# A change to a kernel

A Trainium2 kernel in raw Bass for eight cores. Each change is traced through the code before it is run; then its result is given, and at the end why.

## The inputs

From the reference program:

~~~python
D_MODEL = 1024
BATCH = 8
SEQ = 2048
DEPTH = 1
CHUNK = 64
SSD_HEADS = 16
SSD_HEAD_DIM = 64
SSD_INNER = SSD_HEADS * SSD_HEAD_DIM
SSD_GROUPS = 2
SSD_STATE = 128
SSD_CONV = 4
SSD_SCAN_CHUNK = CHUNK
CONV_DIM = SSD_INNER + 2 * SSD_GROUPS * SSD_STATE
SB_HEADS = 16
SB_HEAD_DIM = 64
SB_INNER = SB_HEADS * SB_HEAD_DIM
SB_BLOCK = 128
N_BRANCH = 2
IN_SIZES = (SSD_INNER, CONV_DIM, SSD_HEADS, SB_INNER, SB_INNER, SB_INNER, SB_INNER, N_BRANCH * D_MODEL)
IN_COLS = sum(IN_SIZES)
EPS = 1e-6
def setup_inputs(seed: int = 0) -> dict:
    key = jax.random.key(seed)
    ks = jax.random.split(key, 16)
    f32 = jnp.float32
    x = jax.random.normal(ks[0], (BATCH, SEQ, D_MODEL), f32)
    norm_pre = 1.0 + 0.05 * jax.random.normal(ks[1], (DEPTH, D_MODEL), f32)
    w_in = jax.random.normal(ks[2], (DEPTH, D_MODEL, IN_COLS), f32) * D_MODEL ** -0.5
    b_gate = 0.02 * jax.random.normal(ks[3], (DEPTH, N_BRANCH * D_MODEL), f32)
    conv_w = jax.random.normal(ks[4], (DEPTH, SSD_CONV, CONV_DIM), f32) * SSD_CONV ** -0.5
    conv_b = 0.02 * jax.random.normal(ks[5], (DEPTH, CONV_DIM), f32)
    u = jax.random.uniform(ks[6], (DEPTH, SSD_HEADS), f32)
    dt0 = jnp.exp(u * (math.log(0.1) - math.log(0.001)) + math.log(0.001))
    dt_bias = dt0 + jnp.log(-jnp.expm1(-dt0))
    a_log = jnp.log(jax.random.uniform(ks[7], (DEPTH, SSD_HEADS), f32, 1.0, 16.0))
    d_skip = 1.0 + 0.05 * jax.random.normal(ks[8], (DEPTH, SSD_HEADS), f32)
    ssd_norm = 1.0 + 0.05 * jax.random.normal(ks[9], (DEPTH, SSD_INNER), f32)
    w_ssd_proj = jax.random.normal(ks[10], (DEPTH, SSD_INNER, D_MODEL), f32) * SSD_INNER ** -0.5
    w_sb_proj = jax.random.normal(ks[11], (DEPTH, SB_INNER, D_MODEL), f32) * SB_INNER ** -0.5
    w_out = jax.random.normal(ks[12], (DEPTH, D_MODEL, D_MODEL), f32) * D_MODEL ** -0.5
    norm_post = 1.0 + 0.05 * jax.random.normal(ks[13], (DEPTH, D_MODEL), f32)
    return {"x": x, "norm_pre": norm_pre, "w_in": w_in, "b_gate": b_gate,
            "conv_w": conv_w, "conv_b": conv_b, "dt_bias": dt_bias, "a_log": a_log,
            "d_skip": d_skip, "ssd_norm": ssd_norm, "w_ssd_proj": w_ssd_proj,
            "w_sb_proj": w_sb_proj, "w_out": w_out, "norm_post": norm_post}
~~~

## The kernel

This version passes the check below. Parts that the changes do not touch are left out, as marked.

~~~python
import numpy as np
import concourse.bass as bass
import concourse.mybir as mybir
from concourse.bass_utils import run_bass_kernel_spmd
F32 = mybir.dt.float32
BF16 = mybir.dt.bfloat16
AF = mybir.ActivationFunctionType
ALU = mybir.AluOpType
L = 2048
D = 1024
NT = 16
EPS = 1e-6
C_ZSSD, C_XBC, C_DT, C_Q, C_K, C_V, C_ZSB, C_G = 0, 1024, 2560, 2576, 3600, 4624, 5648, 6672
NCONST = 6
(CI_ID, CI_LE, CI_GT, CI_ONES, CI_NEGGE, CI_MASKM) = range(6)
NXB = 8
NSLOT = 20
NWT = 6
NSZ = 20
GS = [slice(0, 512), slice(512, 1024)]
def make_consts():
    a = np.arange(128)
    ident = (a[:, None] == a[None, :]).astype(np.float32)
    le = (a[:, None] <= a[None, :]).astype(np.float32)
    gt = (a[:, None] > a[None, :]).astype(np.float32)
    ones = np.ones((128, 128), np.float32)
    negge = -(a[:, None] >= a[None, :]).astype(np.float32)
    maskm = np.where(a[:, None] >= a[None, :], 0.0, 3.0e38).astype(np.float32)
    return np.concatenate([ident, le, gt, ones, negge, maskm], axis=1)
def make_fold():
    k, c, j = np.arange(128)[:, None, None], np.arange(16)[None, :, None], np.arange(32)[None, None, :]
    f = (j < c) | ((j == c) & (k == 127))
    return f.astype(np.float32).reshape(128, 512)
class Sig:
    def __init__(self, nc, name, table):
        self.h = nc.alloc_semaphore(name)
        self.known = table.get(name, {})
        self.made = {}
        self.n = 0
    def up(self, key, by=1):
        self.n += by
        self.made[key] = self.n
        return self.h, by
    def at(self, key):
        return self.h, (self.known[key] if self.known else 1)
class Emptied:
    def __init__(self, a, v):
        self.a, self.v = a, v
    def at(self, key):
        return self.a.at(key) if key in self.a.known else self.v.at(key)
class Lane:
    def __init__(self, e):
        self.e = e
        self.passed = {}
    def wait_ge(self, h, v):
        if self.passed.get(id(h), 0) < v:
            self.passed[id(h)] = v
            self.e.wait_ge(h, v)
class Unit:
    def __init__(self, kind, m, x, g, kd):
        self.kind, self.m, self.x, self.g, self.kd = kind, m, x, g, kd
        self.n = 16 if kind == "v" else 8
        self.cost = 256 if kind == "v" else 512
        self.bank = None
        self.closes = False
        self.key = ("u", kind, x, g, kd)
class Step:
    def __init__(self):
        self.ph, self.first, self.grp = 0, False, []
        self.drain, self.micro_a, self.micro_f = [], [], []
        self.bg_a, self.bg_c, self.bg_f = [], [], []
        self.need_qk, self.need_post = {}, {}
        self.mask_a, self.mask_b, self.mask_e = [], [], []
        self.posts, self.folds = [], []
        self.zload = []
def plan_items():
    items = []
    for qt in range(4):
        items += [("qk", 2 * qt), ("v", qt), ("qk", 2 * qt + 1)]
    return items
def plan_attention():
    P = Step()
    items = plan_items()
    units = []
    for m, (kind, x) in enumerate(items):
        if kind == "v":
            us = [Unit("v", m, x, t, 0) for t in range(NT - 2, -1, -2)]
        else:
            us = [Unit("qk", m, x, g, kd) for g in (3, 2, 1, 0) for kd in range(2)]
        us[-1].closes = True
        units += us
    order = []
    for qt in range(4):
        order += [2 * qt] * 16 + [2 * qt + 1] * 8
    zunits = [Unit("z", u, j, g, 0) for u, (j, g) in enumerate([(j, g) for g in (2, 3) for j in range(4)])]
    done = {}
    free = [5, 6, 7]
    pos = dict(u=0, c=0, z=0, zc=0, credit=0, z0=False, z1=False)
    bank = {}
    def one(seq, u, c):
        if c == 0:
            u.bank = free.pop(0)
        if seq and seq[-1][0] is u:
            seq[-1] = (u, seq[-1][1], c + 1)
        else:
            seq.append((u, c, c + 1))
        if c + 1 == u.n:
            free.append(u.bank)
    def bg_one(seq):
        u = units[pos["u"]]
        one(seq, u, pos["c"])
        pos["c"] += 1
        if pos["c"] == u.n:
            done[(u.kind, u.x, u.g, u.kd)] = 1
            pos["u"] += 1
            pos["c"] = 0
        return u.cost
    def bg_step(seq, cur, budget):
        pos["credit"] += budget
        while pos["credit"] > 0:
            k = pos["u"]
            if k == len(units) and cur == 7 and pos["z0"]:
                if pos["z"] == len(zunits):
                    pos["credit"] = 0
                    return
                u = zunits[pos["z"]]
                one(seq, u, pos["zc"])
                pos["zc"] += 1
                if pos["zc"] == u.n:
                    pos["z"] += 1
                    pos["zc"] = 0
                pos["credit"] -= u.cost
                continue
            if not (pos["c"] or (k < len(units) and order[k] < cur + 2)):
                pos["credit"] = 0
                return
            pos["credit"] -= bg_one(seq)
    def need(seq, key):
        while key not in done:
            bg_one(seq)
    P.pre, P.pre2 = [], []
    need(P.pre, ("qk", 0, 0, 1))
    need(P.pre, ("v", 0, 8, 0))
    need(P.pre2, ("v", 0, 4, 0))
    def ssd_lists(c):
        pre = [[("sub", c, 0)], [("sub", c, 1)], [("lim", c, 0)], [("lim", c, 1)]]
        sp = [[("scores", c, 0)], [("mscf", c, 0)], [("yoff", c, 0)], [("yoffm", c, 0)], [("yoff", c, 1), ("xwf", c, 0)],
              [("yoffm", c, 1)], [("yinit", c, 0)], [("state", c, 0)], [("statea", c, 0)], [("state", c, 1), ("yinit", c, 1)],
              [("statea", c, 1)], [("yadd", c, 0)], [("yadd", c, 1), ("nextload", c, 0)]]
        if c == 0:
            sp = [[], [], [], [], [], [], [], [("scores", 0, 0)], [("mscf", 0, 0)], [("xwf", 0, 0)], [("yinit", 0, 0)],
                  [("state", 0, 0)], [("statea", 0, 0)], [("state", 0, 1), ("yinit", 0, 1)], [("statea", 0, 1)],
                  [("nextload", 0, 0)]] + pre
        else:
            sp = [[("ev", c - 1, 0)]] + sp + pre
        ex = [[], [("expo", c, 0)], [("expo", c, 1), ("attn", c, 0)], [("attn", c, 1), ("diag", c, 0)],
              [("diaga", c, 0), ("diag", c, 1)], [("diaga", c, 1), ("gate", c, 0), ("nextseg", c, 0)],
              [("sq", c, 0), ("gate", c, 1), ("prevb", c, 0)], [("sq", c, 1), ("prevb", c, 1)],
              [("norm", c, 0), ("norm", c, 1)], [("tr", c, 0)]]
        return sp, ex
    takes = {"scores": "sc", "yoff": "yo", "state": "st", "diag": "dg", "tr": "tr"}
    gives = {"mscf": "sc", "yoffm": "yo", "statea": "st", "diaga": "dg", "ev": "tr"}
    def idle(n, c):
        return (n in ("yoff", "yoffm", "yadd") and c == 0) or (n in ("xwf", "state", "statea", "prevb", "nextload", "nextseg") and c == NT - 1)
    def run_micro(seq, m):
        used = False
        for n, c, g in m:
            if idle(n, c):
                continue
            if n in takes:
                bank[(takes[n], c, g)] = free.pop(0)
                used = True
            if n in gives:
                free.append(bank[(gives[n], c, g)])
            seq.append((n, c, g))
        return used
    tasks, groups = [], []
    for hp in range(8):
        for Qs in ((3, 0), (2, 1)):
            blocks = []
            base = 0
            for u, Q in enumerate(Qs):
                nblk = 4 * Q + 4
                for idx in range(nblk):
                    c = nblk - 1 - idx
                    i = c - 4 * Q
                    blocks.append(dict(hp=hp, Q=Q, u=u, idx=idx, c=c, i=i, q0=max(i, 0) * 128, slot=base + c, n_blocks=nblk,
                                       part=int(nblk > 8 and c < 8), closes=c == 0 or (nblk > 8 and c == 8)))
                base += nblk
            for ph in range(2):
                tl = [dict(T, ph=ph) for T in blocks]
                tasks += tl
                st_ = 2 if ph else 1
                for k_ in range(0, len(tl), st_):
                    groups.append(tl[k_:k_ + st_])
    slot_prev, wt_prev = {}, {}
    for n, T in enumerate(tasks):
        T["n"] = n
    for n, T in enumerate(tasks):
        if T["ph"] == 0:
            T["over"] = slot_prev.get(T["slot"])
        else:
            T["src"] = next(X for X in tasks[n - 1::-1] if X["ph"] == 0 and X["slot"] == T["slot"])
            slot_prev[T["slot"]] = T
            T["wt_over"] = wt_prev.get(n % NWT)
            wt_prev[n % NWT] = T
    P.tasks = tasks
    late, queue, unfolded = [], [], []
    lists = [ssd_lists(c) for c in range(NT)]
    def masks(seq):
        for T in late:
            T["age"] += 1
        while late and late[0]["age"] >= 2 - late[0]["ph"]:
            seq.append(late.pop(0))
    def folds(seq, n, atleast):
        ready = [T for T in unfolded if T["n"] <= n - (3 if T["i"] >= 0 else 2)]
        if len(ready) < atleast and not any(T["closes"] for T in ready):
            return
        for T in ready:
            unfolded.remove(T)
            seq.append(T)
    def room(T, folding, m):
        w = 512 - T["q0"]
        cols = 3 * w - 60
        if folding:
            cols -= 240 + sum(min(280, 532 - X["q0"]) for X in folding)
        for n, c, g in m:
            cols -= {"scores": 280, "yoff": 530, "state": 530, "diag": 600, "tr": 1100}.get(n, 0) if not idle(n, c) else 0
        return cols
    P.steps = []
    ex = []
    for gi in range(len(groups) + 2):
        S = Step()
        P.steps.append(S)
        grp = groups[gi] if gi < len(groups) else []
        prv = groups[gi - 1] if 0 < gi <= len(groups) else []
        ph = grp[0]["ph"] if grp else 0
        first = bool(grp) and (not prv or prv[0]["ph"] != ph)
        S.ph, S.first, S.grp = ph, first, grp
        if first:
            if ph == 0:
                sp, ex = lists.pop(0)
                queue += sp
            else:
                while queue:
                    run_micro(S.drain, queue.pop(0))
                if not lists:
                    ex = ex[1:] + [[("ev", NT - 1, 0)]]
                queue += ex
        if ph == 0:
            for T in grp:
                S.need_qk[T["n"]] = []
                need(S.need_qk[T["n"]], ("qk", T["hp"], T["Q"], 1))
                need(S.need_qk[T["n"]], ("qk", T["hp"], T["c"] // 4, 1))
                folds(S.folds, T["n"], 4)
                unfolded.append(T)
        while first and ph == 1 and late:
            S.mask_a.append(late.pop(0))
        if ph == 1:
            used = run_micro(S.micro_a, queue.pop(0)) if queue else False
            if prv[0]["idx"] == 0 and not prv[0]["u"]:
                bg_step(S.bg_a, grp[0]["hp"], 5 * 512)
            elif first:
                pass
            elif not used:
                bg_step(S.bg_a, grp[0]["hp"], 1024 if grp[1]["q0"] >= 256 or grp[0]["q0"] >= 256 else 512)
        for T in (groups[gi - 2] if gi >= 2 else []):
            if T["ph"] == 1:
                S.posts.append(T)
                S.need_post[T["n"]] = []
                need(S.need_post[T["n"]], ("v", T["hp"] // 2, T["c"] - T["c"] % 2, 0))
        if ph == 1:
            masks(S.mask_b)
            if first:
                S.folds += unfolded
                unfolded.clear()
            for k, T in enumerate(grp):
                S.need_qk[T["n"]] = []
                need(S.need_qk[T["n"]], ("qk", T["hp"], T["Q"], 1))
                need(S.need_qk[T["n"]], ("qk", T["hp"], T["c"] // 4, 1))
                if k == 0 and first:
                    bg_step(S.bg_c, T["hp"], 512)
        if not pos["z0"] and pos["u"] >= len(units) - 16 and not (pos["u"] == len(units) - 16 and pos["c"]):
            pos["z0"] = True
            S.zload.append(0)
        if not pos["z1"] and pos["u"] == len(units):
            pos["z1"] = True
            S.zload.append(1)
        if ph == 0:
            masks(S.mask_e)
        for T in grp:
            T["age"] = 0
            late.append(T)
        if grp and ph == 0:
            m = queue.pop(0) if queue else []
            bg_step(S.bg_f, grp[0]["hp"], room(grp[0], S.folds, m) + (512 if first else 0))
            run_micro(S.micro_f, m)
    P.tail_micro, P.tail_bg = [], []
    while queue:
        run_micro(P.tail_micro, queue.pop(0))
    while pos["z"] < len(zunits):
        u = zunits[pos["z"]]
        one(P.tail_bg, u, pos["zc"])
        pos["zc"] += 1
        if pos["zc"] == u.n:
            pos["z"] += 1
            pos["zc"] = 0
    P.bank, P.units, P.zunits, P.items = bank, units, zunits, items
    P.ends = {}
    for T in tasks:
        P.ends[(T["hp"], T["ph"])] = T["n"]
    P.after_item = {}
    for u in units:
        if u.closes:
            P.after_item[u.m] = u.key
    return P
def plan_front():
    F = Step()
    zt = list(range(NT))
    F.z_at = {}
    for t in range(-1, NT):
        F.z_at[t] = [zt.pop(0) for _ in range(2 if 3 <= t < 5 else 1 if t >= 5 else 0)]
    F.z_rest = zt
    first9 = [(b, g) for b in range(3) for g in range(3)]
    F.proj_at = {}
    for t in range(-1, NT):
        F.proj_at[t] = [first9.pop(0) for _ in range(2 if t >= 13 else 0)]
    F.proj_rest = first9
    zq = [(t, 1) for t in range(NT)]
    F.zq = {}
    for i in range(12):
        F.zq[(i, "a")] = [zq.pop(0) for _ in range(3 if i >= 10 else 0)]
        F.zq[(i, "b")] = [zq.pop(0) for _ in range(1 if 3 <= i + 2 < 12 else 0)]
        F.zq[(i, "c")] = [zq.pop(0) for _ in range(1 if i == 0 else 0)]
    turn = []
    for t in range(-1, NT):
        turn += [(x, 0) for x in F.z_at[t]]
    turn += [(x, 0) for x in F.z_rest]
    for i in range(12):
        for w in "abc":
            turn += F.zq[(i, w)]
    F.z_turn = {z: n for n, z in enumerate(turn)}
    return F
def plan_merge():
    M = Step()
    zunits = [(j, g) for g in (2, 3) for j in range(4)]
    M.zrest = [(0, j, g) for g in (0, 1) for j in range(4)] + [(1, j, g) for g in range(4) for j in range(4)]
    free = list(range(NSZ))
    gq = [[], [], [], []]
    M.place, M.over, M.gates_at, M.raw_at, M.gates_d0 = {}, {}, {}, {}, {}
    user = {}
    def silu(hp, g):
        k = free.pop(0)
        M.place[(hp, g)] = k
        M.over[(hp, g)] = user.get(k)
        gq[g].append((k, hp))
    def gate(g, seq):
        k, hp = gq[g].pop(0)
        user[k] = (hp, g)
        free.append(k)
        seq.append((hp, g))
    nraw = 0
    for n, (i2, j, g) in enumerate(M.zrest):
        silu(4 * i2 + j, g)
        M.gates_at[n] = []
        for g_ in (0, 1):
            while len(gq[g_]) > 2:
                gate(g_, M.gates_at[n])
        M.raw_at[n] = None
        if n >= 8 and nraw < 8:
            j, g = zunits[nraw]
            silu(j, g)
            M.raw_at[n] = (nraw, j, g)
            nraw += 1
    for g in range(4):
        M.gates_d0[g] = []
        while gq[g]:
            gate(g, M.gates_d0[g])
    return M
def program(nc, table):
    def din(name, shape):
        return nc.dram_tensor(name, list(shape), F32, kind="ExternalInput").ap()
    x_d = din("x", [L, D])
    w_in = din("w_in", [D, 8720])
    wssd_d = din("w_ssd_proj", [D, D])
    wsb_d = din("w_sb_proj", [D, D])
    wout_d = din("w_out", [D, D])
    cst_d = din("cst", [128, NCONST * 128])
    npre_d = din("npre_pc", [128, 8])
    npost_d = din("npost_bc", [128, D])
    ssdn_d = din("ssdn_bc", [128, D])
    bgate_d = din("bgate_pc", [128, 16])
    convw_d = din("convw_pc", [128, 48])
    convb_d = din("convb_pc", [128, 12])
    hv_d = din("headvec_bc", [128, 48])
    fold_d = din("fold", [128, 512])
    y_d = nc.dram_tensor("y", [L, D], F32, kind="ExternalOutput").ap()
    cs_dr = nc.dram_tensor("cs_rows", [256, 128], F32).ap()
    sz_dr = nc.dram_tensor("sz_rows", [L, 1024], BF16).ap()
    xs_dr = nc.dram_tensor("xs_rows", [L, 1024], BF16).ap()
    bt_dr = nc.dram_tensor("bt_rows", [L, 256], BF16).ap()
    bc_dr = nc.dram_tensor("bc_feat", [4, 128, L], BF16).ap()
    yn_dr = nc.dram_tensor("yn_feat", [NT, 128, 1024], BF16).ap()
    og_dr = nc.dram_tensor("og_feat", [8, 128, L], BF16).ap()
    w_in_v = w_in.rearrange("(c p) e -> p c e", p=128)
    wssd_v = wssd_d.rearrange("(c p) e -> p c e", p=128)
    wsb_v = wsb_d.rearrange("(c p) e -> p c e", p=128)
    wout_v = wout_d.rearrange("(c p) e -> p c e", p=128)
    F, P, M = plan_front(), plan_attention(), plan_merge()
    bank_of = P.bank
    def sb(name, shape, dt=F32):
        return nc.alloc_sbuf_tensor(name, list(shape), dt)
    cf = sb("cf", [128, NCONST * 128], F32)
    cb = sb("cb", [128, NCONST * 128], BF16)
    def CF(i):
        return cf[:, i * 128:(i + 1) * 128]
    def CB(i):
        return cb[:, i * 128:(i + 1) * 128]
    npre = sb("npre", [128, 8])
    bgate = sb("bgate", [128, 16])
    convw = sb("convw", [128, 48])
    convb = sb("convb", [128, 12])
    hv = sb("hv", [128, 48])
    hT = sb("hT", [128, 8, L], BF16)
    psall = nc.alloc_psum_tensor("ps", [128, 8, 512], F32)
    ps = [psall[:, i, :] for i in range(8)]
    def psbf(i):
        return ps[i].bitcast(BF16)
    wst = [sb("wst%d" % i, [128, 8, 512], BF16) for i in range(2)]
    mhalf = sb("mhalf", [128, 2])
    m0 = (nc.sbuf_base, nc.sbuf_top)
    qT, kT, vtok = [], [], []
    for i in range(2):
        qT.append(sb("qT%d" % i, [128, L], BF16))
        kT.append(sb("kT%d" % i, [128, L], BF16))
        vtok.append(sb("vtok%d" % i, [128, NT, 256], BF16))
    dkeep = sb("dkeep", [128, 2, NT, 16])
    exa = sb("exa", [128, 3, NT, 16])
    fold = sb("fold_c", [128, 16, 32], BF16)
    zraw = [qT[0][:, 1024 * a:1024 * a + 1024].bitcast(F32) for a in range(2)]
    zraw += [kT[0][:, 1024 * a:1024 * a + 1024].bitcast(F32) for a in range(2)]
    zraw += [vtok[0][:, 4 * a:4 * a + 4, :].bitcast(F32).rearrange("p a b -> p (a b)") for a in range(4)]
    mC = (nc.sbuf_base, nc.sbuf_top)
    region = sb("region", [128, 4 * D])
    dts = region[:, 0:1792].rearrange("p (k t h) -> p k t h", k=7, t=NT)
    csT = region[:, 2560:2816].rearrange("p (k l) -> p k l", k=2)
    aneg = region[:, 2816:2832]
    xmore = sb("xmore", [128, (NXB - 4) * D])
    xbuf = [region[:, i * D:(i + 1) * D] for i in range(4)] + [xmore[:, i * D:(i + 1) * D] for i in range(NXB - 4)]
    hb = [sb("hb%d" % i, [128, D], BF16) for i in range(2)]
    junk = sb("junk", [128, D], BF16)
    stat = sb("stat", [128, 2 * NT])
    wz = sb("wz", [128, 8, 1040], BF16)
    xraw = [sb("xraw%d" % i, [128, 3 + L]) for i in range(3)]
    acc = [sb("acc%d" % i, [128, L]) for i in range(2)]
    xcT = [sb("xcT%d" % i, [128, L], BF16) for i in range(2)]
    zst = [sb("zst%d" % i, [128, 512], BF16) for i in range(4)]
    xst = [sb("xst%d" % i, [128, 8, 128], BF16) for i in range(4)]
    nc.sbuf_base, nc.sbuf_top = mC
    ssdn = sb("ssdn", [128, D])
    spt = sb("spt", [128, NSLOT, 2, 512], BF16)
    carry = [sb("carry%d" % i, [128, 256], BF16) for i in range(3)]
    wtb = [sb("wtb%d" % i, [128, 2, 512], BF16) for i in range(NWT)]
    ogst = [sb("ogst%d" % i, [128, 512], BF16) for i in range(2)]
    sz = [sb("sz%d" % i, [128, 1024], BF16) for i in range(2)]
    xsc = [sb("xsc%d" % i, [128, 1024], BF16) for i in range(2)]
    bct = [sb("bct%d" % i, [128, 4, 128], BF16) for i in range(2)]
    btk = [sb("btk%d" % i, [128, 256], BF16) for i in range(2)]
    seg = sb("seg", [128, 16, 128])
    xw = sb("xw", [128, 1024], BF16)
    msc = sb("msc", [128, 256])
    attnT = sb("attnT", [128, 16, 128], BF16)
    yA = sb("yA", [128, 1024])
    yB = sb("yB", [128, 1024])
    gn = sb("gn", [128, 1024], BF16)
    ynst = sb("ynst", [128, 1024], BF16)
    prev = sb("prev", [128, 1024])
    prevbf = sb("prevbf", [128, 1024], BF16)
    sst = sb("sst", [128, 8])
    nc.sbuf_base, nc.sbuf_top = m0
    mergedT = sb("mergedT", [128, 8, L], BF16)
    wA = sb("wA", [128, 8, 1024], BF16)
    wB = sb("wB", [128, 8, 1024], BF16)
    ynT = sb("ynT", [128, NT, 1024], BF16)
    ogG = sb("ogG", [128, 4, 8, 512], BF16)
    szt = [sb("szt%d" % i, [128, 512], BF16)[:] for i in range(4)]
    szt += [mergedT[:, 4 + i // 4, (i % 4) * 512:(i % 4) * 512 + 512] for i in range(16)]
    npost = sb("npost", [128, D])
    fin = sb("fin", [128, D])
    st2 = sb("st2", [128, 4 * NT])
    gs = [sb("gs%d" % i, [128, 512]) for i in range(2)]
    tt = [sb("tt%d" % i, [128, 512]) for i in range(2)]
    gjunk = wB[:, 0:2, 512:1024]
    xr = []
    for t in range(NT):
        g_, j_ = t // 4, t % 4
        if j_ < 2:
            xr.append(ynT[:, 4 * g_ + 2 * j_:4 * g_ + 2 * j_ + 2, :].bitcast(F32).rearrange("p a b -> p (a b)"))
        else:
            xr.append(ogG[:, g_, 4 * (j_ - 2):4 * (j_ - 2) + 4, :].bitcast(F32).rearrange("p a b -> p (a b)"))
    sigs = []
    def sig(name):
        sigs.append((name, Sig(nc, name, table)))
        return sigs[-1][1]
    filled = [sig("filled%d" % i) for i in range(8)]
# ... lines 506 to 539 left out
    def z_place(t, hf):
        n = F.z_turn[(t, hf)]
        return 6 + n % 2, n % 4
    def item_w(m):
        i_, h_ = 1 - (m % 4) // 2, m % 2
        return i_, h_, wst[i_][:, :, h_ * 256:(h_ + 1) * 256]
    def proj_bank(cbk, g):
        return 2 + (cbk * 4 + g) % 4
    def heads(ap):
        return ap.rearrange("p (h d) -> p h d", h=8)
    def carry_of(T):
        return 2 * T["part"] if T["n_blocks"] > 8 else 1
    def sp_ap(T):
        return spt[:, T["slot"], :, T["q0"]:512]
    def tensor(e):
        pe = Lane(e)
        held = {}
        def take(b, key):
            if b in held:
                pe.wait_ge(*emptied[b].at(held[b]))
            held[b] = key
        def proj_g(cbk, g):
            b, key = proj_bank(cbk, g), ("xp", cbk, g)
            take(b, key)
            pe.wait_ge(*d_wst[(cbk // 4) % 2][0].at(("xw", cbk // 4)))
            for t in range(4 * g, 4 * g + 4):
                pe.wait_ge(*emptied[t % 2].at(("hT", t)))
            wt, coff = wst[(cbk // 4) % 2], (cbk % 4) * 128
            for c in range(8):
                ins = e.matmul(ps[b][:], lhsT=wt[:, c, coff:coff + 128], rhs=hT[:, c, g * 512:(g + 1) * 512],
                               start=(c == 0), stop=(c == 7))
            ins.then_inc(*filled[b].up(key))
# ... lines 572 to 584 left out
        def trans(cbk):
            if not 0 <= cbk < 10:
                return
            src = xcT[cbk % 2]
            pe.wait_ge(*silued.at(cbk))
            for half_ in range(2):
                take(half_, ("t", cbk))
                for i in range(8):
                    t = half_ * 8 + i
                    ins = e.transpose(out=psbf(half_)[:, i * 128:(i + 1) * 128], in_=src[:, t * 128:(t + 1) * 128],
                                      identity=CB(CI_ID))
                ins.then_inc(*filled[half_].up(("t", cbk)))
# ... lines 597 to 643 left out
        for i in range(12):
# ... lines 645 to 666 left out
            if i == 4:
                pe.wait_ge(*d_cf.at(0))
                pe.wait_ge(*dt_dve.at("a"))
                for k_, ci in enumerate((CI_LE, CI_GT, CI_ONES)):
                    b, off = 6 + k_ // 2, (k_ % 2) * 256
                    if off == 0:
# ... lines 673 to 726 left out
        def slot_wait(T):
            n = T["n"]
            if n >= 2:
                pe.wait_ge(*weighed.at(n - 2))
        def qk(T, opens):
            hp, q0, c, Q = T["hp"], T["q0"], T["c"], T["Q"]
            par, b0 = hp % 2, 2 * (T["n"] % 2)
            bg(S.need_qk[T["n"]])
# ... lines 735 to 738 left out
            for a_ in range(2):
                pr = slice(64 * a_, 64 * a_ + 64)
                ins = e.matmul(ps[b0 + a_][:, q0:512], lhsT=kT[par][pr, c * 128:(c + 1) * 128],
                               rhs=qT[par][pr, Q * 512 + q0:(Q + 1) * 512], start=opens,
                               stop=T["ph"] == 0 or not opens, skip_group_check=True)
            if T["ph"] == 0 or not opens:
                ins.then_inc(*logits.up(T["n"]))
        def cum(T, opens):
            q0 = T["q0"]
            b0 = 2 * (T["n"] % 2)
            sap = sp_ap(T)
            X = T["src"]
# ... lines 751 to 756 left out
            for a_ in range(2):
                ins = e.matmul(ps[b0 + a_][:, q0:512], lhsT=CB(CI_NEGGE), rhs=sap[:, a_, :], start=opens, stop=not opens,
                               skip_group_check=True)
            if not opens:
                ins.then_inc(*logits.up(T["n"]))
        def fold_sums(T):
            hp, Q, c, q0 = T["hp"], T["Q"], T["c"], T["q0"]
            if T["idx"] == 0:
                take(4, ("fold", hp, Q))
# ... lines 766 to 771 left out
            for half_ in range(2):
                lo, hi = max(q0, 256 * half_), 256 * half_ + 256
                if lo >= hi:
                    continue
# ... lines 776 to 783 left out
        for S in P.steps:
            ssd(S.drain)
            if S.ph == 0:
                for T in S.grp:
                    qk(T, True)
                for T in S.folds:
                    fold_sums(T)
            ssd(S.micro_a)
            bg(S.bg_a)
            for T in S.posts:
                hp, q0, c, Q, idx = T["hp"], T["q0"], T["c"], T["Q"], T["idx"]
                qt, j = hp // 2, hp % 2
                bg(S.need_post[T["n"]])
                u = unit_at[("v", qt, c - c % 2, 0)]
                pe.wait_ge(*emptied[u.bank].at(u.key))
# ... lines 799 to 801 left out
                if T["i"] >= 0:
                    pe.wait_ge(*masked.at(T["n"]))
                w_ = wtb[T["n"] % NWT]
                for a_ in range(2):
                    ins = e.matmul(ps[4][64 * a_:64 * a_ + 64, q0:512],
                                   lhsT=vtok[qt % 2][:, c, j * 128 + 64 * a_:j * 128 + 64 * a_ + 64], rhs=w_[:, a_, q0:512],
                                   start=(idx == 0), stop=(c == 0), skip_group_check=True)
                if c == 0:
# ... lines 810 to 812 left out
            if S.ph == 1:
                A_, B_ = S.grp
# ... lines 815 to 817 left out
                qk(B_, True)
                for T in S.folds:
                    fold_sums(T)
                cum(B_, False)
            bg(S.bg_f)
            ssd(S.micro_f)
        ssd(P.tail_micro)
# ... lines 825 to 838 left out
        for n in range(4):
            zsb_mm(n)
        for n in range(len(M.zrest) - 4):
            zsb_mm(n + 4)
        for d in range(8):
# ... lines 844 to 882 left out
    def d_gate(d):
        return (d + 1) % 2
    def scalar(e):
        act = Lane(e)
        def square(t):
            act.wait_ge(*d_x[t % NXB].at(t))
            if t:
                act.wait_ge(*squared.at(t - 1))
            e.activation(out=junk[:], in_=xbuf[t % NXB], func=AF.Square, scale=1.0 / 32.0,
                         accum_out=stat[:, 2 * t:2 * t + 1]).then_inc(*squared.up(t))
        def z_out(t, hf):
            b, k_ = z_place(t, hf)
            act.wait_ge(*filled[b].at(("z", t, hf)))
            if F.z_turn[(t, hf)] >= 4:
                act.wait_ge(*d_zst[k_].at(F.z_turn[(t, hf)] - 4))
            e.activation(out=zst[k_][:], in_=ps[b][:], func=AF.Silu).then_inc(*emptied[b].a.up(("z", t, hf)))
        def evac(cbk, g):
            b = proj_bank(cbk, g)
            act.wait_ge(*filled[b].at(("xp", cbk, g)))
            if cbk >= 3:
                act.wait_ge(*tapped.at((cbk - 3, 0)))
            e.activation(out=xraw[cbk % 3][:, 3 + g * 512:3 + (g + 1) * 512], in_=ps[b][:], func=AF.Copy).then_inc(
                *emptied[b].a.up(("xp", cbk, g)))
        def ident(cbk):
            for g in range(4):
                act.wait_ge(*emptied[proj_bank(cbk, g)].at(("xp", cbk, g)))
            act.wait_ge(*padded.at(cbk % 3))
            act.wait_ge(*d_convw.at(0))
            act.wait_ge(*d_convb.at(0))
            if cbk >= 2:
                act.wait_ge(*silued.at(cbk - 2))
            e.activation(out=acc[cbk % 2][:], in_=xraw[cbk % 3][:, 3:3 + L], func=AF.Identity,
                         scale=convw[:, cbk * 4 + 3:cbk * 4 + 4], bias=convb[:, cbk:cbk + 1]).then_inc(*tap0.up(cbk))
        def silu(cbk):
            act.wait_ge(*tapped.at((cbk, 0)))
            if 2 <= cbk < 12 and cbk - 2 < 10:
                act.wait_ge(*filled[1].at(("t", cbk - 2)))
            if cbk >= 10:
                act.wait_ge(*d_bc[cbk % 2].at(cbk - 2))
            e.activation(out=xcT[cbk % 2][:], in_=acc[cbk % 2][:], func=AF.Silu).then_inc(*silued.up(cbk))
# ... lines 923 to 982 left out
        def ssd(seq):
            for name, c, g in seq:
                if name == "expo":
                    sg = seg[:, g * 8:(g + 1) * 8, :]
                    act.wait_ge(*seg_dve.at(("lim", c, g)))
                    e.activation(out=sg, in_=sg, func=AF.Exp).then_inc(*seg_act.up((c, g)))
        for S in P.steps:
            ssd(S.drain)
            ssd(S.micro_a)
            for T in S.grp:
                n, q0 = T["n"], T["q0"]
                b0 = 2 * (n % 2)
                act.wait_ge(*logits.at(n))
                if T["ph"] == 0:
                    dst, fn, over = sp_ap(T), AF.Softplus, T["over"]
                    if over is not None:
                        act.wait_ge(*logits.at(over["n"]))
                else:
                    dst, fn, over = wtb[n % NWT][:, :, q0:512], AF.Exp, T["wt_over"]
                    if over is not None:
                        if over["c"] == 0:
                            act.wait_ge(*filled[4].at(("pv", over["hp"], over["Q"])))
                        else:
                            act.wait_ge(*valued.at(over["n"]))
                e.activation(out=dst, in_=psall[:, b0:b0 + 2, q0:512], func=fn).then_inc(*weighed.up(n))
            ssd(S.micro_f)
        ssd(P.tail_micro)
        attention_over(act)
        for n in range(len(M.zrest)):
            i2, j, g = M.zrest[n]
            k, over = M.place[(4 * i2 + j, g)], M.over[(4 * i2 + j, g)]
# ... lines 1014 to 1042 left out
    def front_over(l):
        l.wait_ge(*filled[z_place(15, 1)[0]].at(("z", 15, 1)))
        l.wait_ge(*silued.at(11))
        l.wait_ge(*tapped.at((11, 0)))
        for k_ in range(4):
            l.wait_ge(*d_zst[k_].at(28 + k_))
            l.wait_ge(*d_xst[k_].at((9 if k_ >= 2 else 8, k_ % 2)))
        for k_ in range(2):
            l.wait_ge(*d_bc[k_].at(10 + k_))
        l.wait_ge(*d_cs.at(0))
# ... lines 1053 to 1065 left out
    def vector(e):
        dve = Lane(e)
        def evac(cbk, g):
            b = proj_bank(cbk, g)
            dve.wait_ge(*filled[b].at(("xp", cbk, g)))
            e.tensor_copy(out=xraw[cbk % 3][:, 3 + g * 512:3 + (g + 1) * 512], in_=ps[b][:]).then_inc(
                *emptied[b].v.up(("xp", cbk, g)))
# ... lines 1073 to 1282 left out
        def mask(seq):
            for T in seq:
                if T["i"] < 0:
                    continue
                n = T["n"]
                dst = sp_ap(T) if T["ph"] == 0 else wtb[n % NWT][:, :, T["q0"]:512]
                dve.wait_ge(*weighed.at(n))
                e.tensor_tensor(out=dst[:, :, 0:128], in0=dst[:, :, 0:128],
                                in1=CB(CI_MASKM).unsqueeze(1).to_broadcast([128, 2, 128]), op=ALU.min).then_inc(*masked.up(n))
        def folded(seq):
            for T in seq:
                if T["closes"]:
                    hp, Q, k = T["hp"], T["Q"], carry_of(T)
                    dve.wait_ge(*filled[4].at(("fold", hp, Q, T["c"])))
                    if (hp, Q) not in ((0, 3), (0, 0)):
                        dve.wait_ge(*d_carry[k].at(carry_before(hp, Q) + (3,)))
                    ins = e.tensor_copy(out=carry[k][:], in_=ps[4][:, 0:256])
                    if T["c"]:
                        ins.then_inc(*part_out.up((hp, Q)))
                    else:
                        ins.then_inc(*emptied[4].v.up(("fold", hp, Q)))
        for S in P.steps:
            ssd(S.drain)
            if S.ph == 0:
                for T in S.grp:
                    bg(S.need_qk[T["n"]])
                folded(S.folds)
            mask(S.mask_a)
            ssd(S.micro_a)
            bg(S.bg_a)
            if S.ph == 1:
                bg(S.need_qk[S.grp[0]["n"]])
                bg(S.bg_c)
                bg(S.need_qk[S.grp[1]["n"]])
                folded(S.folds)
            for T in S.posts:
                bg(S.need_post[T["n"]])
                if T["c"] == 0:
                    hp, Q = T["hp"], T["Q"]
# ... lines 1322 to 1327 left out
            mask(S.mask_e)
            bg(S.bg_f)
            ssd(S.micro_f)
        ssd(P.tail_micro)
        bg(P.tail_bg)
        attention_over(dve)
        zn = {(4 * i2 + j, g): n for n, (i2, j, g) in enumerate(M.zrest)}
        def gates(seq):
            for hp, g in seq:
                dve.wait_ge(*d_ogl[g].at(0))
                if (hp, g) in zn:
                    n = zn[(hp, g)]
                    dve.wait_ge(*emptied[n % 4].at(("zs", n)))
                else:
                    dve.wait_ge(*raw_silu.at((hp, g)))
                e.tensor_tensor(out=ogG[:, g, hp, :], in0=ogG[:, g, hp, :], in1=szt[M.place[(hp, g)]], op=ALU.mult).then_inc(
                    *og_gated.up((hp, g)))
        for n in range(len(M.zrest)):
            gates(M.gates_at[n])
        for d in range(8):
# ... lines 1348 to 1377 left out
    def carry_before(hp, Q):
        return {3: (hp - 1, 2), 0: (hp - 1, 1), 2: (hp, 3), 1: (hp, 0)}[Q]
    def og_before(hp, Q):
        return {3: (hp - 1, 1), 0: (hp - 1, 2), 2: (hp, 0), 1: (hp, 3)}[Q]
    def gpsimd(e):
        pool = Lane(e)
        def rstd(t):
            ss, rs = stat[:, 2 * t:2 * t + 1], stat[:, 2 * t + 1:2 * t + 2]
            pool.wait_ge(*squared.at(t))
            e.tensor_scalar(out=ss, in0=ss, scalar1=EPS, scalar2=None, op0=ALU.add).then_inc(*rstd_ready.up((t, 0)))
            pool.wait_ge(*rstd_ready.at((t, 0)))
            pool.wait_ge(*half.at(0))
            e.tensor_tensor(out=rs, in0=ss, in1=mhalf[:, 0:1], op=ALU.pow).then_inc(*rstd_ready.up((t, 1)))
        def item_load(m):
            if m >= len(P.items):
                return
            i_, h_, wt = item_w(m)
# ... lines 1395 to 1438 left out
        def loads(seq):
            for u, c0, c1 in seq:
                if c1 == u.n and u.closes:
                    item_load(u.m + 4)
        def ssd(seq):
            for name, c, g in seq:
                if name == "sq":
                    pool.wait_ge(*y_sq.at((c, g)))
                    if c > 0:
                        pool.wait_ge(*normed.at((c - 1, g)))
                    e.tensor_scalar(out=sst[:, 2 + g:3 + g], in0=sst[:, g:g + 1], scalar1=1.0 / 512, scalar2=EPS,
                                    op0=ALU.mult, op1=ALU.add).then_inc(*y_rs.up((c, g, 0)))
                    pool.wait_ge(*y_rs.at((c, g, 0)))
                    e.tensor_tensor(out=sst[:, 4 + g:5 + g], in0=sst[:, 2 + g:3 + g], in1=mhalf[:, 0:1], op=ALU.pow).then_inc(
                        *y_rs.up((c, g, 1)))
# ... lines 1454 to 1456 left out
        for S in P.steps:
            ssd(S.drain)
            if S.ph == 0:
                for T in S.grp:
                    loads(S.need_qk[T["n"]])
            ssd(S.micro_a)
            loads(S.bg_a)
            if S.ph == 1:
                loads(S.need_qk[S.grp[0]["n"]])
                loads(S.bg_c)
                loads(S.need_qk[S.grp[1]["n"]])
            for T in S.posts:
                loads(S.need_post[T["n"]])
            for k in S.zload:
                u = unit_of[P.after_item[9 + 2 * k]]
                pool.wait_ge(*filled[u.bank].at(u.key))
                e.dma_start(out=wst[1 - k][:], in_=w_in_v[:, :, C_ZSB + 512 * k:C_ZSB + 512 * k + 512]).then_inc(
                    *d_wst[1 - k][0].up("zsb%d" % k, 16))
            loads(S.bg_f)
            ssd(S.micro_f)
        ssd(P.tail_micro)
        attention_over(pool)
        def load_ab(d):
            if d < 8:
                cs_ = slice(d * 128, (d + 1) * 128)
                e.dma_start(out=wA[:, :, cs_], in_=wssd_v[:, :, cs_]).then_inc(*d_wA[d].up(0, 16))
                e.dma_start(out=wB[:, :, cs_], in_=wsb_v[:, :, cs_]).then_inc(*d_wB[d].up(0, 16))
        def load_gate(d):
            i = d_gate(d)
            if d == 0:
                pool.wait_ge(*filled[3].at(("zs", 7)))
            elif d == 1:
                pool.wait_ge(*filled[3].at(("zs", 23)))
            else:
                pool.wait_ge(*filled[4 * (((d - 2) * 4 + 3) % 2) + 3].at(("m", d - 2, 3)))
            for k_ in range(2):
                e.dma_start(out=wst[i][:, :, k_ * 128:k_ * 128 + 128],
                            in_=w_in_v[:, :, C_G + k_ * 1024 + d * 128:C_G + k_ * 1024 + d * 128 + 128]).then_inc(
                    *d_wst[i][k_].up(("gate", d), 16))
# ... lines 1496 to 1512 left out
    def sync(e):
        sp = Lane(e)
        def load_x(t):
            if t >= NXB:
                sp.wait_ge(*h_ready[t % 2].at(t - NXB))
                sp.wait_ge(*squared.at(t - NXB))
            e.dma_start(out=xbuf[t % NXB], in_=x_d[t * 128:(t + 1) * 128, :]).then_inc(*d_x[t % NXB].up(t, 16))
        def z_store(t, hf):
            b, k_ = z_place(t, hf)
            sp.wait_ge(*emptied[b].at(("z", t, hf)))
            e.dma_start(out=sz_dr[t * 128:(t + 1) * 128, hf * 512:(hf + 1) * 512], in_=zst[k_][:]).then_inc(
                *d_zst[k_].up(F.z_turn[(t, hf)], 16))
# ... lines 1525 to 1567 left out
        def load_seg(c):
            for g in range(2):
                if c > 0:
                    sp.wait_ge(*attn_ready.at((c - 1, g)))
                e.dma_start(out=seg[:, g * 8:(g + 1) * 8, :].rearrange("p h l -> p (h l)"),
                            in_=cs_dr[c * 16 + g * 8:c * 16 + g * 8 + 8, :].rearrange("h l -> (h l)").unsqueeze(0).to_broadcast(
                                [128, 1024])).then_inc(*d_seg[g].up(c, 16))
        def load_chunk(c):
            k_ = c % 2
            rows = slice(c * 128, (c + 1) * 128)
            if c >= 2:
                b = bank_of[("dg", c - 2, 1)]
                sp.wait_ge(*filled[b].at(("dg", c - 2, 1)))
                sp.wait_ge(*gated.at((c - 2, 1)))
            e.dma_start(out=xsc[k_][:], in_=xs_dr[rows, :]).then_inc(*d_chunk[k_][0].up(c, 16))
            e.dma_start(out=bct[k_][:], in_=bc_dr.rearrange("k p l -> p k l")[:, :, rows]).then_inc(*d_chunk[k_][1].up(c, 16))
            e.dma_start(out=btk[k_][:], in_=bt_dr[rows, :]).then_inc(*d_chunk[k_][2].up(c, 16))
            e.dma_start(out=sz[k_][:], in_=sz_dr[rows, :]).then_inc(*d_chunk[k_][3].up(c, 16))
        def ssd(seq):
            for name, c, g in seq:
                if name == "nextload":
                    load_chunk(c + 1)
                elif name == "nextseg":
                    load_seg(c + 1)
                elif name == "ev":
                    b = bank_of[("tr", c, 0)]
                    sp.wait_ge(*emptied[b].at(("tr", c, 0)))
                    e.dma_start(out=yn_dr[c], in_=ynst[:]).then_inc(*d_yn.up(c, 16))
# ... lines 1596 to 1598 left out
        for S in P.steps:
            ssd(S.drain)
            ssd(S.micro_a)
            for T in S.folds:
                if T["closes"]:
                    hp, Q, c, k = T["hp"], T["Q"], T["c"], carry_of(T)
# ... lines 1605 to 1609 left out
                    for x in range(4):
                        a_, q_ = x // 2, 256 * (x % 2)
                        e.dma_start(out=spt[127:128, T["slot"]:T["slot"] + end - c, a_, q_:q_ + 256],
                                    in_=carry[k][32 * x + c:32 * x + end, :]).then_inc(*d_carry[k].up((hp, Q, x), 16))
            for T in S.posts:
                if T["c"] == 0:
                    hp, Q = T["hp"], T["Q"]
# ... lines 1617 to 1646 left out
        def _(e):
            tensor(e)
        @block.scalar
        def _(e):
            scalar(e)
        @block.vector
        def _(e):
            vector(e)
        @block.gpsimd
        def _(e):
            gpsimd(e)
        @block.sync
        def _(e):
            sync(e)
    return {name: s.made for name, s in sigs}
def build():
    table = program(bass.Bass("TRN2", target_bir_lowering=False), {})
    nc = bass.Bass("TRN2", target_bir_lowering=False)
    program(nc, table)
    return nc
def prep_inputs(inputs):
# ... lines 1668 to 1687 left out
    for b in range(8):
        m = dict(shared)
        m["x"] = np.ascontiguousarray(x[b])
        in_maps.append(m)
    return in_maps
def kernel(**inputs):
    in_maps = prep_inputs(inputs)
    nc = build()
    res = run_bass_kernel_spmd(nc, in_maps, core_ids=list(range(8)))
    return np.stack([np.asarray(r["y"], dtype=np.float32) for r in res.results], axis=0)
~~~

## The check

Each version is built for the chip and then run in the instruction-level simulator with its race detector on. The run must end, and the outputs must be finite and agree with the reference within bounds. A version can fail by a data race, a semaphore race, a deadlock, NaN or inf, wrong values, a read of memory that it has not written, or a refusal by the build. The simulator fills memory that was never written with NaN and refuses most reads of bytes that still belong to an earlier tile.

## Change 1, to the kernel above

~~~diff
--- before.py
+++ after.py
@@ -15,7 +15,7 @@
 (CI_ID, CI_LE, CI_GT, CI_ONES, CI_NEGGE, CI_MASKM) = range(6)
 NXB = 8
 NSLOT = 20
-NWT = 6
+NWT = 8
 NSZ = 20
 GS = [slice(0, 512), slice(512, 1024)]
 def make_consts():
@@ -213,23 +213,27 @@
         while late and late[0]["age"] >= 2 - late[0]["ph"]:
             seq.append(late.pop(0))
     def folds(seq, n, atleast):
-        ready = [T for T in unfolded if T["n"] <= n - (3 if T["i"] >= 0 else 2)]
+        ready = [T for T in unfolded if T["n"] <= n - (5 if T["i"] >= 0 else 2)]
         if len(ready) < atleast and not any(T["closes"] for T in ready):
             return
         for T in ready:
             unfolded.remove(T)
             seq.append(T)
-    def room(T, folding, m):
+    def room(T, folding, posts, m):
         w = 512 - T["q0"]
         cols = 3 * w - 60
+        if posts:
+            cols -= 240 + sum(532 - X["q0"] for X in posts)
         if folding:
             cols -= 240 + sum(min(280, 532 - X["q0"]) for X in folding)
         for n, c, g in m:
             cols -= {"scores": 280, "yoff": 530, "state": 530, "diag": 600, "tr": 1100}.get(n, 0) if not idle(n, c) else 0
         return cols
+    exps = [k for k, g in enumerate(groups) if g[0]["ph"] == 1]
+    post_at = {k + 3 for k in exps[0::2]}
     P.steps = []
     ex = []
-    for gi in range(len(groups) + 2):
+    for gi in range(len(groups) + 3):
         S = Step()
         P.steps.append(S)
         grp = groups[gi] if gi < len(groups) else []
@@ -264,11 +268,10 @@
                 pass
             elif not used:
                 bg_step(S.bg_a, grp[0]["hp"], 1024 if grp[1]["q0"] >= 256 or grp[0]["q0"] >= 256 else 512)
-        for T in (groups[gi - 2] if gi >= 2 else []):
-            if T["ph"] == 1:
-                S.posts.append(T)
-                S.need_post[T["n"]] = []
-                need(S.need_post[T["n"]], ("v", T["hp"] // 2, T["c"] - T["c"] % 2, 0))
+        for T in (groups[gi - 3] + groups[gi - 2] if gi in post_at else []):
+            S.posts.append(T)
+            S.need_post[T["n"]] = []
+            need(S.need_post[T["n"]], ("v", T["hp"] // 2, T["c"] - T["c"] % 2, 0))
         if ph == 1:
             masks(S.mask_b)
             if first:
@@ -293,7 +296,7 @@
             late.append(T)
         if grp and ph == 0:
             m = queue.pop(0) if queue else []
-            bg_step(S.bg_f, grp[0]["hp"], room(grp[0], S.folds, m) + (512 if first else 0))
+            bg_step(S.bg_f, grp[0]["hp"], room(grp[0], S.folds, S.posts, m) + (512 if first else 0))
             run_micro(S.micro_f, m)
     P.tail_micro, P.tail_bg = [], []
     while queue:
~~~

### Trace

1. Hunks in order.
- `NWT = 6` becomes 8. This touches the `wtb` buffers, the `n % NWT` slots, `wt_over`, and 4 KiB more SBUF per partition.
- `folds`: a masked block (`i >= 0`) is ready at `n - 5` instead of `n - 3`; an unmasked one stays at `n - 2`. This touches the order of folds into PSUM bank 4, `part_out`, `filled[4]` and the `carry` tiles.
- `room` takes `posts` and subtracts columns, which touches only the background budget.
- `exps` and `post_at` are new, and the loop becomes `range(len(groups) + 3)`.
- Posts come in batches: `groups[gi - 3] + groups[gi - 2]` when `gi in post_at`. This touches `valued`, `wtb` reads and bank 4.
- `room(...)` gets its new argument at its one call.

2. Space. Up to `mhalf`: cf 3072, cb 1536, small tables 528, hT 32768, wst 16384, mhalf 8, giving 54296 bytes. qT, kT and vtok add 32768, and dkeep, exa and fold 6144, giving 93208. The attention set from `ssdn` to `sst`, with `wtb` at 8 × 2048 = 16384, comes to 110112. The total is 203320 bytes, against about 208 KiB (212992) usable per the Trainium skill's SBUF page. It fits with about 9,500 bytes to spare.

3. Does every exponential group get its post? Each `Qs` pair has 16 + 4 or 12 + 8 blocks, so 20 tasks per phase: 20 groups in phase 0 and 10 in phase 1. `exps[0::2]` therefore never pairs across phases. For k = 20, `post_at` holds 23, which takes groups 20 and 21. For k = 28 it holds 31, the second step of the next phase 0, the step at which group 29 was posted before as well. At the end, with G groups, k = G − 2 posts at G + 1, inside the range. The additional step G + 2 has an empty `grp` and no post.

4. Can a batch mix two accumulations in bank 4? Q=3 fills 8 groups, Q=0 two, Q=2 six and Q=1 four; all are even. One batch of four tasks lies in one Q, so `start=(idx == 0)` and `stop=(c == 0)` stay at batch edges, and no batch has to evacuate bank 4 in its middle.

5. Does a `wtb` slot get overwritten before its late post, or does ACT wait on a post that waits on ACT? Tasks 20 to 39 use slots 4 to 7, 0 to 7, 0 to 7. Task 28 overwrites task 20's slot and waits `valued.at(20)`, or `filled[4]` when that task has `c == 0`. Task 20 is in group 20, posted at step 23; task 28 is in group 24. PE issues the post of step 23 before the work of step 24. Group 25 overwrites group 21, also posted at step 23. Task 60 takes slot 4, last held by task 36 (group 28), posted at step 31, well before. The ring closes in both directions.

6. Do the posts have their masks? Group 21's masked tasks enter `late` at the end of step 21 and leave it in step 22's `mask_b`. DVE reaches that before step 23. For group 29, `mask_e` of step 30 takes it. The PE wait `masked.at(T["n"])` is met by an earlier DVE step.

7. Folding, Q=3 first (tasks 0 to 15, in phase 0 of hp 0). Blocks 0 to 3 are masked (c = 15 to 12), 4 to 15 unmasked. At n = 6, ready holds 0, 1, 4: three, too few. At n = 7 it holds 0, 1, 2, 4, 5: five, so they go out and block 3 stays behind. Does a sum lose block 3? Block 7 (c = 8) closes and becomes ready at n = 9, with 3 already ready from n = 8. Since `unfolded` keeps order, 3 precedes 7. The opening blocks 0 and 2 still come ahead of 3 and 4, and additions into one bank commute. Q=3 is reordered but complete when it closes.

8. Folding, Q=2 (tasks 40 to 51). Here `nblk` = 12, so idx 0 to 3 are c = 11, 10, 9, 8, all masked with i = 3, 2, 1, 0. Task 43 (c = 8) has `closes` by `nblk > 8 and c == 8`. Tasks 44, 45, … are c = 7, 6, … with `part` = 1 and unmasked.
- Before the change, at n = 46: masked up to 43 and unmasked up to 44, so the sequence is 40, 41, 42, 43, 44.
- After it, at n = 46: masked up to 41, unmasked up to 44, so 40, 41, 44; three, none closing.
- At n = 47: masked up to 42, unmasked up to 45, so 40, 41, 42, 44, 45. Five is enough, and they are emitted.
- At n = 48: 43 and 46 are ready and 43 closes, so the sequence is 43, 46.
The second part's blocks 44 and 45 now go into bank 4 before the block that closes the first part.

9. Does that reordering damage the first carry by value? `make_fold` gives block c rows `j < c` and row `j == c`. Block c = 7 adds only to rows 0 to 7. The first part's carry is taken from `carry[k][32 * x + c:32 * x + end, :]` starting at c = 8, so its rows are untouched. Values alone would survive.

10. What about the handshake between the two parts? DVE waits `filled[4].at(("fold", hp, Q, T["c"]))` for c = 8, copies `ps[4][:, 0:256]` to `carry[k]`, then increments `part_out.up((hp, Q))`. In the passing order PE issues block 44 right after block 43 in the same fold list, into the same bank. Per the Trainium skill's PSUM page, a TensorE write and a VectorE read of one bank and quadrant at once raise an error, so some PE wait on `part_out` must stand between 43 and 44. Its line is in the omitted part of `fold_sums`: either ahead of the first second-part block (c = 7 or `part`), or after the closing block.

11. Following the first placement: at step n = 47 PE reaches task 44 and waits for `part_out` of (0, 2). That increment comes from DVE after `filled[4]` of ("fold", 0, 2, 8), made by task 43. Task 43 is in the fold list of n = 48, behind task 44 in PE's own stream. PE waits for DVE, DVE for task 43, and task 43 is behind PE's wait. `part_out` counts once per (hp, Q), so an earlier increment, (0, 3), cannot satisfy the value for (0, 2). No other engine prints an increment of it. That is a cycle.

12. Following the second placement: PE would pass 44 and 45, then at n = 48 issue 43, wait, and issue 46; values hold by step 9. Nothing printed decides between the placements. Six omitted lines directly follow `take(4, ...)`, ahead of the first matmul, where block 43's and 44's input waits also belong; a wait at the entry of the second part is the natural reading.

13. Remaining places. The `room` budget only moves background units; `one` allots and frees banks in the planned order, and posts take no bank from `free`. Q=0 and Q=1 have at most 8 blocks and one part, so late masked folds only delay their single close; leftovers go to the first phase-1 step through `S.folds += unfolded`, in order.

14. Weighing: batched posts, ring size and space close. The altered fold threshold breaks first in, first out exactly where a masked block closes a part, in Q=2, on every schedule. The expected first failure is the TensorE queue stopping at task 44 on `part_out`, with VectorE waiting for task 43's fold. The doubt lies only in the omitted position of that wait.

Verdict before the run: it deadlocks (chance of passing: 13 in 100).

### Result

The version deadlocked.

~~~text
DeadlockException: Deadlock detected!
simulate(): machine quiescent with 5 timeline(s) still parked — deadlock:
  Core 0: DVE waits for PE, PE waits for DVE.
  Core 0: DVE is stuck at I-12331 (EventSemaphore, just before kernel.py:1302): filled4 (Sem104) is 17 and must be >= 18. PE I-1917 (Matmult, kernel.py:781) would add 1, but comes 16 instructions after I-1901, where PE is stuck; 94 more instructions would add to it.
  Core 0: PE is stuck at I-1901 (EventSemaphore, just before kernel.py:781): part_out (Sem181) is 1 and must be >= 2. DVE I-12333 (TensorCopy, kernel.py:1302) would add 1, but comes 2 instructions after I-12331, where DVE is stuck; 14 more instructions would add to it.
  Core 0: PL is stuck at I-14794 (EventSemaphore, just before kernel.py:1406): filled6 (Sem106) is 27 and must be >= 29. PE I-1935 (Matmult, kernel.py:619) would add 1, but comes 34 instructions after I-1901, where PE is stuck; 86 more instructions would add to it.
  Core 0: ACT is stuck at I-10144 (EventSemaphore, just before kernel.py:1010): logits (Sem173) is 48 and must be >= 49. PE I-1912 (Matmult, kernel.py:744) would add 1, but comes 11 instructions after I-1901, where PE is stuck; 591 more instructions would add to it.
  Core 0: SP is stuck at I-15283 (EventSemaphore, just before kernel.py:1615): part_out (Sem181) is 1 and must be >= 2. DVE I-12333 (TensorCopy, kernel.py:1302) would add 1, but comes 2 instructions after I-12331, where DVE is stuck; 14 more instructions would add to it.
~~~

## Trying a fix

Steps 8 and 11 found this. PE at I-1901 is task 44 awaiting the second part_out, (0, 2), with the first from (0, 3); DVE I-12331 awaits filled4 = 18 from task 43's fold, I-1917, 16 instructions behind. ACT, PL and SP starve behind these two. Folds must leave in block order.

~~~diff
--- before.py
+++ after.py
@@ -214,5 +214,9 @@
             seq.append(late.pop(0))
     def folds(seq, n, atleast):
-        ready = [T for T in unfolded if T["n"] <= n - (5 if T["i"] >= 0 else 2)]
+        ready = []
+        for T in unfolded:
+            if T["n"] > n - (5 if T["i"] >= 0 else 2):
+                break
+            ready.append(T)
         if len(ready) < atleast and not any(T["closes"] for T in ready):
             return
~~~

Stopping at the first unready block keeps the distance of 5 and gives 40 to 46 at n = 48, so 43 precedes 44. Q=3 regains block order too. Q=1 leaves all eight folds, 52 to 59, to the first exponential step; its posts begin three steps later, so bank 4 should be free. Larger fold batches lower the background budget, but need still supplies required units. The remaining risk is an omitted line tied to batched posts, or a fault hidden by the early stop. Chance of passing: 82 in 100.

The patched version passed the check.

The pass confirms that taking folds in block order ends the deadlock; the patched version was not run on a chip. The patch cures the fault and keeps the distance of 5, the batched posts and eight `wtb` slots. It gives up early folding: unmasked blocks wait behind masked ones in Q=3 and Q=1 too, more order than 43 before 44 needs. The run did not test the `room` hunk alone.

## Why change 1 failed

The deciding rule comes from the code: an engine's stream passes a wait only when its count arrives, and here the count needs a later instruction of the same stream. Before the change the same distances of 3 and 2 could not misplace a closing masked block, since the next unmasked one became ready on the same n. A chip would be harmed too: the Trainium skill's hang page names unsatisfiable semaphore waits as a cause of hangs (not run).

The trace in hindsight. The verdict was right. Step 8 found the deciding order and step 11 the cycle; recounting the ready lists gives the same. One clause of step 13 is false: that in Q=0 and Q=1 late masked folds only delay the single close. Their closing tasks, 19 and 59, were left over to the first phase-1 step before the change too, and in Q=1 the change reorders as well: at n = 59 the list is 52, 53, 54, 56, 57, so 56 and 57 overtake 55. With one part there and 59 still last, this opens no cycle. Step 14's "exactly where a masked block closes a part, in Q=2" is too narrow for the same reason, and step 7 had already shown 4 and 5 overtaking 3 in Q=3. Steps 10 to 12 rested on left-out lines of `fold_sums`: where the `part_out` wait stands was inferred. The message supports the first placement: TensorE is stuck at I-1901, before the matmul that adds the 49th `logits` and before I-1917, which adds to `filled4`. Step 12's second placement would have let it pass. Step 6 also leaned on unprinted VectorE lines for `mask_b`. The space sum of 203320 bytes recounts.

To carry over. When a change alters the readiness delays of entries in one queue, check whether a later entry can now overtake an earlier one. If the later entry waits for a count that cannot arrive until the overtaken entry has run, even when another engine makes the increment, the in-order engine that runs both blocks itself. Here the overtaken entry closed an accumulation.
